# A change to a kernel

A Trainium2 kernel in raw Bass. Each change is traced through the code before it is run; then its result is given, and at the end why.

## The inputs

From the reference program:

~~~python
D_MODEL = 1024
BATCH = 1
SEQ = 256
DEPTH = 2
DEC_BATCH = 8
DEC_SEQ = 1
PAST_LEN = 1024
PAGE_SIZE = 128
N_POOL_LAYERS = (DEPTH + 1) // 2
N_NSA_LAYERS = DEPTH // 2
POOL_WINDOWS = (2, 4, 8, 16)
N_POOL_GROUPS = len(POOL_WINDOWS)
POOL_GROUP = D_MODEL // N_POOL_GROUPS
POOL_BUF = max(POOL_WINDOWS) - 1
N_HEADS = 16
HEAD_DIM = D_MODEL // N_HEADS
N_KV_HEADS = 4
GQA = N_HEADS // N_KV_HEADS
CMP_BLOCK = 32
SLC_BLOCK = 64
SLC_TOPK = 16
WINDOW = 512
Q_BLOCK = 64
N_BRANCH = 3
KV_W = N_KV_HEADS * HEAD_DIM
Q_W = N_HEADS * HEAD_DIM
NSA_IN_COLS = Q_W + 6 * KV_W + N_BRANCH * N_HEADS
FORCE_BONUS = 1000.0
D_FF = 3584
N_EXPERTS = 8
TOP_K = 2
EPS = 1e-6
NEG = -1e30
kernel_name = 'pool_nsa_hybrid_decode_step'
_drawn_inputs = setup_inputs
def setup_inputs(seed: int = 0) -> dict:
    key = jax.random.key(seed)
    k = jax.random.split(key, 24)
    f32 = jnp.float32
    n_pages = PAST_LEN // PAGE_SIZE
    n_used = DEC_BATCH * n_pages
    n_phys = n_used + n_used // 4
    win_buf = min(WINDOW, PAST_LEN)
    def nrm(kk, shape, s):
        return jax.random.normal(kk, shape, f32) * s
    page_table = jax.random.permutation(k[5], n_phys)[:n_used].astype(jnp.int32).reshape(DEC_BATCH, n_pages)
    return {
        'x_prompt': nrm(k[0], (BATCH, SEQ, D_MODEL), 1.0),
        'x_sample': nrm(k[1], (DEC_BATCH, DEC_SEQ, D_MODEL), 1.0),
        'state_pool': nrm(k[2], (N_POOL_LAYERS, DEC_BATCH, POOL_BUF, D_MODEL), 1.0),
        'cache_kv': nrm(k[3], (N_NSA_LAYERS, n_phys, PAGE_SIZE, 4, N_KV_HEADS, HEAD_DIM), 1.0),
        'state_win': nrm(k[4], (N_NSA_LAYERS, DEC_BATCH, win_buf, 2, N_KV_HEADS, HEAD_DIM), 1.0),
        'page_table': page_table,
        'norm_mix': 1.0 + nrm(k[6], (DEPTH, D_MODEL), 0.05),
        'w_pool': nrm(k[7], (N_POOL_LAYERS, N_POOL_GROUPS, POOL_GROUP, POOL_GROUP), POOL_GROUP ** -0.5),
        'pool_scale': 0.5 + nrm(k[8], (N_POOL_LAYERS, D_MODEL), 0.05),
        'w_nsa_in': nrm(k[9], (N_NSA_LAYERS, D_MODEL, NSA_IN_COLS), D_MODEL ** -0.5),
        'w_cmp_k': (1.0 + nrm(k[10], (N_NSA_LAYERS, CMP_BLOCK, N_KV_HEADS), 0.1)) / CMP_BLOCK,
        'w_cmp_v': (1.0 + nrm(k[11], (N_NSA_LAYERS, CMP_BLOCK, N_KV_HEADS), 0.1)) / CMP_BLOCK,
        'w_nsa_out': nrm(k[12], (N_NSA_LAYERS, Q_W, D_MODEL), Q_W ** -0.5),
        'norm_ffn': 1.0 + nrm(k[13], (DEPTH, D_MODEL), 0.05),
        'w_ffn_gate': nrm(k[14], (N_POOL_LAYERS, D_MODEL, D_FF), D_MODEL ** -0.5),
        'w_ffn_up': nrm(k[15], (N_POOL_LAYERS, D_MODEL, D_FF), D_MODEL ** -0.5),
        'w_ffn_down': nrm(k[16], (N_POOL_LAYERS, D_FF, D_MODEL), D_FF ** -0.5),
        'w_router': nrm(k[17], (N_NSA_LAYERS, D_MODEL, N_EXPERTS), D_MODEL ** -0.5),
        'w_moe_gate': nrm(k[18], (N_NSA_LAYERS, N_EXPERTS, D_MODEL, D_FF), D_MODEL ** -0.5),
        'w_moe_up': nrm(k[19], (N_NSA_LAYERS, N_EXPERTS, D_MODEL, D_FF), D_MODEL ** -0.5),
        'w_moe_down': nrm(k[20], (N_NSA_LAYERS, N_EXPERTS, D_FF, D_MODEL), D_FF ** -0.5),
        'norm_final': 1.0 + nrm(k[21], (D_MODEL,), 0.05),
    }
def setup_inputs(seed=0):
    import zlib
    import numpy as np
    out = dict(_drawn_inputs(seed))
    spreads = {}
    factors = {'w_cmp_k': 8.0, 'w_cmp_v': 6.163}
    for name, (base, spread) in spreads.items():
        noise = np.random.default_rng([zlib.crc32(name.encode()), seed]).standard_normal(out[name].shape)
        drawn = base * np.exp(spread * noise) if base else spread * noise
        out[name] = __import__('jax').numpy.asarray(drawn.astype(out[name].dtype))
    for name, factor in factors.items():
        out[name] = (out[name] * factor).astype(out[name].dtype)
    return out
~~~

## The kernel

This version passes the check below. Parts that the changes do not touch are left out, as marked.

~~~python
from contextlib import ExitStack
import numpy as np
import concourse.bass as bass
from concourse import mybir
F32 = mybir.dt.float32
I32 = mybir.dt.int32
ALU = mybir.AluOpType
ACT = mybir.ActivationFunctionType
AX = mybir.AxisListType.X
P = 128
D = 1024
NC = D // P
TP = 256
TS = 8
T = TP + TS
# ... lines 16 to 34 left out
NE = 8
# ... lines 36 to 40 left out
TT = T // 3
CT = 32
NT = 3
CAP = NT * CT
ITEM_TILES = (3, 2, 3, 2, 3, 2, 3, 3)
OFFSETS = (0, 64, 96, 160, 192, 256)
NR = len(OFFSETS)
NTC = 3
# ... lines 49 to 101 left out
class Steps:
    def __init__(self, eng, sem):
        self.eng, self.sem, self.n, self.per, self.it = eng, sem, 0, 0, None
    def __call__(self, ins):
        ins.then_inc(self.sem, 1)
        self.n += 1
    def settle(self):
        if self.it is None:
            self.eng.wait_ge(self.sem, self.n)
        else:
            self.eng.wait_ge(self.sem, self.it * self.per + self.n)
# ... lines 113 to 121 left out
def build(nc, x_prompt, x_sample, state_pool, cache_kv, state_win, page_table, norm_mix, w_pool, pool_scale,
# ... lines 123 to 127 left out
    with ctx:
        def sb(name, shape, dt=F32):
            return ctx.enter_context(nc.sbuf_tensor(name, shape, dt))
        def sem(name):
            return ctx.enter_context(nc.semaphore(name))
        mm = nc.tensor.matmul
        tr = nc.tensor.transpose
# ... lines 135 to 137 left out
        def K(name, rows=P):
            a, n = cols[name]
            return cst[0:rows, a:a + n]
        ident = K("ident")
        ones = K("ones")
        ring = sb("ring", [P, NSLOT, TILE])
        xT = sb("xT", [P, NC, T])
        hT = sb("hT", [P, NC, T])
        vec_rows = sb("vec_rows", [48, P])
        vecT = sb("vecT", [P, 6, NC])
        V_MIX0, V_MIX1, V_FFN0, V_FFN1, V_FINAL, V_POOL = range(6)
        router = sb("router", [P, NC, NE])
        w_gates = sb("w_gates", [P, NC, 48])
        rms = sb("rms", [P, T])
# ... lines 152 to 157 left out
        AR = 15800
        arena = sb("arena", [P, AR])
        banks = ctx.enter_context(nc.psum_tensor("banks", [P, 8, 512], F32))
# ... lines 161 to 174 left out
        sq = sq_f.rearrange("p (c t) -> p c t", c=NC)
# ... lines 176 to 181 left out
        (zkv_f, qT_f, qz_f, kvn_f, kvs, sc_s, sc_w, sc_c, gn_f, pcp_f, kcp_f, vcp_f, vcz_f, pcT, sm,
         sm16, gd_f, gdec, pn_f, spread, qa_f, kcz_f, pst_f) = carve(
            arena[:, :], 12 * T, 8 * T, 2048, 3072, 1536, PAST + 1, WIN + 1, NCMP_D, 3 * 48, 256, 16, 16,
            1024, 256, 16, 64, 48, 3, 2 * TS, 64, 2 * P, 4 * NCMP_P, 4 * 8)
        wq = [arena[:, 20 * T + 2048:20 * T + 2048 + TILE], ring[:, Q_SLOT0, :]]
        gz = rms
# ... lines 188 to 208 left out
        stage = [arena[:, 20 * T + 2048 + 2048 * k:20 * T + 2048 + 2048 * (k + 1)].rearrange("p (n c) -> p n c", n=4)
                 for k in range(3)]
        picked = arena[:, 4752:4752 + 512]
# ... lines 212 to 220 left out
        NEG_MAX, SUM, INV_SUM, WEIGHT = range(4)
# ... lines 222 to 226 left out
        (_, xn_f, xe_f, mh_f, msg_f, mhn_f, ynat, Pm_f, Gm_f, GT, lg_f, l2_f, eq_f, oh1_f, oh2_f, sel_f, gate_f,
         posx_f, gx_f, one, ovr, items_f, yout_f) = carve(
            arena[:, :], NC * T, NTC * D, NC * CAP, 2 * FS * CAP, 2 * FG, 2 * FG, D, NTC * CAP, NTC * CAP, T, 24, 24, 24,
            24, 24, 24, 24, NTC * NR * NE, NTC * NR * NE, 24, 296, 24, 3 * D)
        xn = xn_f.rearrange("p (j d) -> p j d", j=NTC)
        xe = xe_f.rearrange("p (c s) -> p c s", c=NC)
        mh = mh_f.rearrange("p (b n) -> p b n", b=2)
        msg = msg_f.rearrange("p (b n) -> p b n", b=2)
        mhn = mhn_f.rearrange("p (b n) -> p b n", b=2)
        Pm, Gm = (a.rearrange("p (j s) -> p j s", j=NTC) for a in (Pm_f, Gm_f))
        lg, l2, eq, oh1, oh2, sel, gate = (a.rearrange("p (j e) -> p j e", j=NTC)
                                           for a in (lg_f, l2_f, eq_f, oh1_f, oh2_f, sel_f, gate_f))
# ... lines 239 to 244 stand in the diff
        consts_in, vecs_in, xin, xsin, states_in, wpool_in, router_in, wgates_in, wcmp_in, pages_in = (
            sem(n) for n in ("consts_in", "vecs_in", "xin", "xsin", "states_in", "wpool_in", "router_in", "wgates_in",
                             "wcmp_in", "pages_in"))
        tile_in = [sem(f"tile_in{s}") for s in range(NSLOT)]
        kp_in = [sem(f"kp_in{i}") for i in range(NSLOT)]
        vb_in = [sem(f"vb_in{i}") for i in range(NSLOT)]
        stage_in = [sem(f"stage_in{i}") for i in range(3)]
        stored, rows_moved = sem("stored"), sem("rows_moved")
        xt_ps, xt_act, xt_dve, st_ps, st_sb, vec_ps, vec_sb, wkT_ps, wkT_sb, wb_ready = (
            sem(n) for n in ("xt_ps", "xt_act", "xt_dve", "st_ps", "st_sb", "vec_ps", "vec_sb", "wkT_ps", "wkT_sb",
                             "wb_ready"))
        sq_ready, ms_ready, rms_ready, h_ready = (sem(n) for n in ("sq_ready", "ms_ready", "rms_ready", "h_ready"))
        po_ps, po_sb, pooled, mixed, pool_added = (sem(n) for n in ("po_ps", "po_sb", "pooled", "mixed", "pool_added"))
        gu_ps, silu_done, hid_done, down_ps, ffn_added = (sem(n) for n in (
            "gu_ps", "silu_done", "hid_done", "down_ps", "ffn_added"))
        proj_ps, proj_act, proj_dve, nat_ps, nat_act, nat_dve, gates_ps, gate_e, gates_ready = (sem(n) for n in (
            "proj_ps", "proj_act", "proj_dve", "nat_ps", "nat_act", "nat_dve", "gates_ps", "gate_e", "gates_ready"))
        qz_zero, qz_ready, cp_ready, vcp_ps, vcp_sb, rep_ps, vcz_ready, cs_ps, cs_in, cs_exp, cs_w, pcT_ps, pcT_sb = (
            sem(n) for n in ("qz_zero", "qz_ready", "cp_ready", "vcp_ps", "vcp_sb", "rep_ps", "vcz_ready", "cs_ps",
                             "cs_in", "cs_exp", "cs_w", "pcT_ps", "pcT_sb"))
        kt_ps, kt_act, kt_dve, sc_done, comp_ps, comp_read, picked_all, xc_ps, kc_act, kc_dve, kc_used = (sem(n) for n in (
            "kt_ps", "kt_act", "kt_dve", "sc_done", "comp_ps", "comp_read", "picked_all", "xc_ps", "kc_act", "kc_dve", "kc_used"))
        dec_read, dec_max, dec_exp, imp_in, imp_ps, gd_ps, dprob = (sem(n) for n in (
            "dec_read", "dec_max", "dec_exp", "imp_in", "imp_ps", "gd_ps", "dprob"))
        ps_ps, ps_in, ps_max, ps_exp, pw_ready, pt_ps, pt_sb, pv_done, o_sb = (sem(n) for n in (
            "ps_ps", "ps_in", "ps_max", "ps_exp", "pw_ready", "pt_ps", "pt_sb", "pv_done", "o_sb"))
        vcn_ps, vcn_sb, pdt_ps, pdt_sb, od_ps, od_sb, wo_ps, wo_added = (sem(n) for n in (
            "vcn_ps", "vcn_sb", "pdt_ps", "pdt_sb", "od_ps", "od_sb", "wo_ps", "wo_added"))
        xn_ps, xn_act, xn_dve, lg_ps, top_gap, top_exp, sel_ready, pos_ps, table_ready = (sem(n) for n in (
            "xn_ps", "xn_act", "xn_dve", "lg_ps", "top_gap", "top_exp", "sel_ready", "pos_ps", "table_ready"))
        P_ready, G_ready, xe_ps, xe_sb, mgu_ps, msilu, mhid, mt_ps, mt_sb, mdn_ps = (sem(n) for n in (
            "P_ready", "G_ready", "xe_ps", "xe_sb", "mgu_ps", "msilu", "mhid", "mt_ps", "mt_sb", "mdn_ps"))
        gt_ps, gt_sb, yn_sb, so_ps, so_added, yt_ps, yt_act, yt_dve, y_stored = (sem(n) for n in (
# ... lines 278 to 283 stand in the diff
        Q_TILE0 = KV_TILE0 + 3
        O_TILE0 = Q_TILE0 + 2
        assert O_TILE0 + 2 == USES_BEFORE * NSLOT
        N_PROJ = 21
        ROUNDS = 12
        def slot_view(s, shape):
            if shape == "up":
                return ring[:, s, :].rearrange("p (c f) -> p c f", c=NC)
# ... lines 292 to 299 left out
        def ffn_tile(wg, wu, wd, j):
            g, kind = divmod(j, 3)
# ... lines 302 to 313 left out
        def _(sp):
# ... lines 315 to 351 left out
            for t in range(EXPERT_TILES + 5):
# ... lines 353 to 371 left out
                if t == 4:
                    sp.dma_start(router[:, :, :], w_router[0].rearrange("(c p) e -> p c e", p=P)).then_inc(router_in, 16)
# ... lines 374 to 483 left out
        def _(pe):
            def norm_sums(k):
                for c in range(NC):
                    pe.wait_ge(sq_ready, NC * k + c + 1)
                    last = mm(banks[:, 0, 0:T], ones, sq[:, c], start=(c == 0), stop=(c == NC - 1))
                last.then_inc(ms_ready, 1)
            def h_chunk(k, c):
                pe.wait_ge(h_ready, NC * k + c + 1)
            def keep_clock(n, bank):
                for _ in range(n):
                    mm(banks[:, bank, :], ones, cst[:, 0:512], start=True, stop=True)
# ... lines 495 to 497 left out
            for c in range(NC):
                for j in range(2):
                    tr(banks[:, c, j * P:(j + 1) * P], x_nat[:, j, c * P:(c + 1) * P], ident)
                tr(banks[:, c, TP:T], xs_nat[0:TS, c * P:(c + 1) * P], ident[0:TS, 0:TS]).then_inc(xt_ps, 1)
            pe.wait_ge(vecs_in, 6 * 16)
            pe.wait_ge(xt_dve, 3)
            tr(banks[:, 2, 0:48], vec_rows[:, :], ident[0:48, 0:48]).then_inc(vec_ps, 1)
# ... lines 505 to 645 left out
            mm(banks[:, 2, 0:KVW], K("blk_of", NCMP_P), vcn_p[0:NCMP_P, :], start=True, stop=True).then_inc(rep_ps, 1)
# ... lines 647 to 718 left out
            mm(banks[:, 6, 64:112], K("spread_b", TS), gn[0:TS, 2, :], start=True, stop=True).then_inc(gd_ps, 1)
# ... lines 720 to 727 left out
            mm(banks[:, 6, 0:NSLC_D], K("same_kv"), sm16[:, 0:NSLC_D], start=True, stop=True).then_inc(imp_ps, 1)
# ... lines 729 to 755 left out
            def prompt_values(pair):
# ... lines 757 to 762 left out
                for r, kind in enumerate((VS_, VW_)):
                    for t in range(i + 1):
                        for k2 in range(2):
# ... lines 766 to 768 left out
                            last = mm(banks[half, m % 2, i * P:(i + 1) * P], kvn[:, t, c0:c0 + HD],
                                      PT[:, (2 * pair + k2) % 4, at:at + P], start=False, stop=(r == 1 and t == i),
                                      skip_group_check=True)
                            if r == 1 and t == i:
                                last.then_inc(pv_done, 1)
            def decode_values(pair, quarter):
# ... lines 775 to 782 left out
                if quarter == 0:
                    for r, kind in enumerate((VS_, VW_)):
                        for x in range(2):
                            mm(outs[x], PnT[0:TS, r, hs[x]], kvs[0:TS, kind * KVW:(kind + 1) * KVW], start=(r == 0), stop=False)
                    for x, b in enumerate(both):
                        mm(outs[x], PcT[0:NCMP_D, hs[x]], vcn[b][0:NCMP_D, :], start=False, stop=False)
                for c in range(3 * quarter, 3 * quarter + 3):
                    for x, b in enumerate(both):
                        prob = PsT[:, c, hs[x]] if c < 8 else PwT[:, c - 8, hs[x]]
                        last = mm(outs[x], prob, vbuf[b][:, c * KVW:(c + 1) * KVW], start=False, stop=(c == 11))
                        if c == 11:
                            last.then_inc(od_ps, 1)
            def decode_outputs(pair):
                for b in (2 * pair, 2 * pair + 1):
                    pe.wait_ge(od_nat, 2 * pair + 2)
                    for a in range(2):
                        at = KVW + 32 * (b % 2) + NH * a
                        last = tr(banks[:, 6 + pair % 2, at:at + NH], odn[0:NH, b % 2, P * a:P * (a + 1)], ident[0:NH, 0:NH])
                    last.then_inc(odt_ps, 1)
            pe.wait_ge(pcT_sb, 1)
            for p in range(18):
                if p < 16:
                    prompt_scores(p)
                if p == 0:
                    keep_clock(7, 7)
                    pe.wait_ge(vcn_sb, 4)
                    pe.wait_ge(dprob, 1)
                    for c in range(8):
                        last = tr(banks[:, c // 4, (c % 4) * P:(c % 4 + 1) * P], sc_s[:, c * P:(c + 1) * P], ident)
                        if c % 4 == 3:
                            last.then_inc(pdt_ps, 1)
                    for c in range(4):
                        last = tr(banks[:, 2, c * P:(c + 1) * P], sc_w[:, c * P:(c + 1) * P], ident)
                    last.then_inc(pdt_ps, 1)
                    tr(banks[0:NCMP_D, 3, 0:P], sc_c, ident)
                    for r in range(2):
                        last = tr(banks[0:TS, 3, P * (r + 1):P * (r + 2)], pn[:, r, :], ident)
# ... lines 820 to 822 left out
                    decode_values((p - 1) // 4, (p - 1) % 4)
                    prompt_transposes(p - 1)
                if p >= 2:
                    prompt_values(p - 2)
                if p >= 5 and p % 4 == 1:
                    decode_outputs(p // 4 - 1)
            for c in range(2):
# ... lines 830 to 861 stand in the diff
                    mm(banks[0:TT, 6, 32 + NE * j:32 + NE * (j + 1)],
                       K("before", TT) if q == j else ones[0:TT, 0:TT], sel[0:TT, q], start=(q == 0), stop=(q == j))
            for q in range(NTC):
                last = mm(banks[:, 6, 64:64 + NE], ones[0:TT, :], sel[0:TT, q], start=(q == 0), stop=(q == NTC - 1))
            last.then_inc(pos_ps, 1)
            def gather(nt):
                cap = CT * nt
                for c in range(NC):
                    for j in range(NTC):
# ... lines 871 to 882 stand in the diff
                return slice(CT * q, CT * (q + 1)), slice(256 * (k // 4), 256 * (k // 4 + 1))
            def up_at(k):
                q = k % 4
                return slice(CT * q, CT * (q + 1)), slice(256 * (k // 4), 256 * (k // 4 + 1))
            def item_up(i, first, g, nt):
                if g == 0:
                    pe.wait_ge(xe_sb, i * 2 + 2)
# ... lines 890 to 898 left out
                for c in range(NC):
                    for n in range(4 * nt):
# ... lines 901 to 903 left out
                        t, h = divmod(k, 2)
                        rows, at = (gate_at, up_at)[kind](k)
                        last = mm(banks[rows, 2 * kind + g % 2, at], xe[:, c, CT * t:CT * (t + 1)],
                                  (wg, wu)[kind][:, c, 256 * h:256 * (h + 1)],
                                  start=(c == 0 and k < 4), stop=(c == NC - 1), skip_group_check=True)
                last.then_inc(mgu_ps, 1)
            def item_turn(i, first, g, nt):
# ... lines 911 to 913 left out
                for f in range(2):
                    last = tr(banks[:, 6 + g % 2, P * f:P * (f + 1)], mhn[:, g % 2, P * f:P * (f + 1)], ident)
                for f in range(2 * (nt - 2)):
                    last = tr(banks[:, 6 + g % 2, 256 + 64 * f:256 + 64 * (f + 1)],
                              mhn[0:64, g % 2, 256 + P * f:256 + P * (f + 1)], ident[0:64, 0:64])
                last.then_inc(mt_ps, 1)
            def hidden(g, q, t):
                h, f = divmod(q, 2)
                at = P * f + CT * (2 * t + h) if t < 2 else 256 + 64 * f + CT * h
                return mh[:, g % 2, at:at + CT]
            def item_down(i, first, g, nt):
# ... lines 925 to 929 left out
                for s in range(FS):
                    for n in range(4 * nt):
                        place, q = divmod(n, 4)
                        t, h = (q % 2, 2 * (q // 2) + place) if place < 2 else (2, (q + 2) % 4)
                        last = mm(banks[CT * q:CT * (q + 1), 4 + place // 2, 256 * (place % 2):256 * (place % 2 + 1)],
                                  hidden(g, s, t), w[:, s, 256 * h:256 * (h + 1)],
                                  start=(g == 0 and s == 0 and place != 1), stop=(g == NG - 1 and s == FS - 1),
                                  skip_group_check=True)
                last.then_inc(mdn_ps, 1)
            OUT_BANKS = (6, 7, 1, 3)
            def scatter(i, nt):
                pe.wait_ge(gt_sb, i + 1)
                pe.wait_ge(yn_sb, i + 1)
                for c in range(NC):
                    if c >= 4:
                        pe.wait_ge(so_added, i * NC + (NC + c - 3))
                    mm(banks[:, OUT_BANKS[c % 4], 0:T], ynat[0:CT * nt, c * P:(c + 1) * P], GT[0:CT * nt, :],
                       start=True, stop=True).then_inc(so_ps, 1)
            def item(i, first, nt, before, after):
                for g in range(NG):
                    item_up(i, first, g, nt)
                    if g:
                        item_down(i, first, g - 1, nt)
# ... lines 953 to 958 stand in the diff
                for j in range(NTC):
                    last = tr(banks[0:CT * nt, 7, j * TT:(j + 1) * TT], Gm[0:TT, j, 0:CT * nt], ident[0:TT, 0:TT])
                last.then_inc(gt_ps, 1)
                item_down(i, first, NG - 1, nt)
            for i in range(LOOP0):
                item(i, i == 0, ITEM_TILES[i], ITEM_TILES[i - 1], ITEM_TILES[i + 1])
            pe.wait_ge(table_ready, 1)
            count = pe.value_load(n_items[0:1, 0:1], min_val=NE, max_val=MAXI)
            with pe.Fori(LOOP0, count) as i:
                item(i, False, NT, NT, NT)
            scatter(count - 1, NT)
            norm_sums(4)
            keep_clock(6, 7)
            for w in (0, 2, 4, 1, 3, 5):
# ... lines 973 to 979 stand in the diff
        @block.scalar
        def _(act):
            fn = nc.scalar.activation
            def norm(k, added=None, base=0):
                for c in range(NC):
                    if added is None:
                        act.wait_ge(xt_act if c % 2 else xt_dve, c // 2 + 1)
                    else:
                        act.wait_ge(added, base + (c + 1))
                    fn(sq[:, c], xT[:, c], ACT.Square).then_inc(sq_ready, 1)
                act.wait_ge(ms_ready, k + 1)
                fn(rms[:, :], banks[:, 0, 0:T], ACT.Sqrt, bias=eps[:, 0:1], scale=1.0 / D).then_inc(rms_ready, 1)
            for c in range(1, NC, 2):
                act.wait_ge(xt_ps, c + 1)
                nc.scalar.copy(xT[:, c], banks[:, c, 0:T]).then_inc(xt_act, 1)
            act.wait_ge(eps_ready, 1)
            norm(0)
            for hf in range(2):
                act.wait_ge(st_ps, hf + 1)
                nc.scalar.copy(stT_f[:, 480 * hf:480 * (hf + 1)], banks[:, 1 + 2 * hf, 0:480]).then_inc(st_sb, 1)
            for hf in range(2):
                act.wait_ge(po_ps, hf + 1)
                nc.scalar.copy(pool_out[0:POOL_BUF + TS, 512 * hf:512 * (hf + 1)],
                               banks[0:POOL_BUF + TS, 5 + hf, :]).then_inc(po_sb, 1)
            norm(1, pool_added)
            for u in range(FS * NG):
# ... lines 1006 to 1008 left out
                fn(sg[:, u % 2], banks[:, u % 2, 0:T], ACT.Silu).then_inc(silu_done, 1)
            norm(2, ffn_added, NC * (NG - 1))
            for n in range(0, N_PROJ, 2):
                act.wait_ge(proj_ps, n + 1)
                if n < 12:
                    nc.scalar.copy(zkv[:, n], banks[:, n % 4, 0:T]).then_inc(proj_act, 1)
                elif n < 20:
                    nc.scalar.mul(qT[:, (n - 12) // GQA, (n - 12) % GQA], banks[:, n % 4, 0:T], SCALE).then_inc(proj_act, 1)
                else:
                    nc.scalar.copy(gz[0:48, :], banks[0:48, n % 4, 0:T]).then_inc(proj_act, 1)
            for w in range(0, 9, 2):
                act.wait_ge(nat_ps, w + 1)
                j, quad = divmod(w, 3)
                dst = kvn[:, j, 512 * quad:512 * (quad + 1)] if j < 2 else kvs[0:TS, 512 * quad:512 * (quad + 1)]
                nc.scalar.copy(dst, banks[0:(P if j < 2 else TS), 4 + w % 4, :]).then_inc(nat_act, 1)
            act.wait_ge(gates_ps, 1)
            fn(gn[:, 0:2], banks[:, 5, 0:96].rearrange("p (j n) -> p j n", j=2), ACT.Exp, scale=-1.0)
            fn(gn[0:TS, 2], banks[0:TS, 5, 96:144], ACT.Exp, scale=-1.0).then_inc(gate_e, 1)
            act.wait_ge(xc_ps, 1)
            for dst, x in ((kcT, 0), (vcT, 1)):
                for hf in range(2):
                    v = banks[HD * hf:HD * (hf + 1), 0, :].rearrange("p (b n s a k) -> p b a n s k", b=4, n=16, s=2, a=2)
                    for k2 in range(2):
                        nc.scalar.copy(dst[HD * k2:HD * (k2 + 1), 0:4, :, 16 * hf:16 * (hf + 1)], v[:, :, :, :, x, k2]
                                       ).then_inc(kc_act, 1)
            for r in range(ROUNDS):
                for i in (0, 2):
# ... lines 1036 to 1038 left out
                    nc.scalar.copy(KT[:, r % 2, i], banks[:, 4 + i, :]).then_inc(kt_act, 1)
                if r == 4:
                    act.wait_ge(cs_in, 1)
                    fn(pcp_f, pcp_f, ACT.Exp).then_inc(cs_exp, 1)
            act.wait_ge(pcT_ps, 1)
            nc.scalar.copy(pcT, banks[:, 7, 0:TP]).then_inc(pcT_sb, 1)
            act.wait_ge(dec_max, 1)
            fn(sc_c, sc_c, ACT.Exp, bias=sm[:, 0:1], accum_out=sm[:, 3:4]).then_inc(dec_exp, 1)
            for q in range(4):
                act.wait_ge(vcn_ps, q + 1)
                nc.scalar.copy(ring[0:NCMP_D, q // 2, 3072 + 512 * (q % 2):3072 + 512 * (q % 2 + 1)],
                               banks[0:NCMP_D, q, :]).then_inc(vcn_sb, 1)
            act.wait_ge(dec_max, 2)
            fn(sc_s, sc_s, ACT.Exp, bias=sm[:, 1:2], accum_out=sm[:, 4:5])
            fn(sc_w, sc_w, ACT.Exp, bias=sm[:, 2:3], accum_out=sm[:, 5:6]).then_inc(dec_exp, 1)
            for q, dst in enumerate((PsT_f[:, 0:512], PsT_f[:, 512:1024], PwT_f)):
                act.wait_ge(pdt_ps, q + 1)
                nc.scalar.copy(dst, banks[:, q, :]).then_inc(pdt_sb, 1)
            act.wait_ge(pdt_ps, 4)
            nc.scalar.copy(PcT[0:NCMP_D, :], banks[0:NCMP_D, 3, 0:P]).then_inc(pdt_sb, 1)
            nc.scalar.copy(PnT_f[0:TS, :], banks[0:TS, 3, P:3 * P]).then_inc(pdt_sb, 1)
            for p in range(18):
                if p < 16:
                    width = P * (p % 2 + 1)
                    for n in (2 * p, 2 * p + 1):
                        act.wait_ge(ps_max, n + 1)
                        for r in range(2):
                            last = fn(PR[:, n % 4, r, 0:width], PR[:, n % 4, r, 0:width], ACT.Exp,
                                      bias=pst[:, n % 4, NEG_MAX, r:r + 1], accum_out=pst[:, n % 4, SUM, r:r + 1])
                        last.then_inc(ps_exp, 1)
                if 1 <= p < 17:
                    width = 2 * P * ((p - 1) % 2 + 1)
                    for q in (2 * p - 2, 2 * p - 1):
                        act.wait_ge(pt_ps, q + 1)
                        if q >= 4:
                            act.wait_ge(pv_done, q - 3)
                        nc.scalar.copy(PT[:, q % 4, 0:width], banks[:, 2 + q % 2, 0:width]).then_inc(pt_sb, 1)
                if p >= 4 and p % 4 == 0:
                    for b in (p // 2 - 2, p // 2 - 1):
                        rows = slice(32 * (b % 2), 32 * (b % 2) + NH)
                        act.wait_ge(od_ps, b + 1)
# ... lines 1080 to 1089 stand in the diff
                cap = CT * nt
                for hf in range(2):
                    nc.scalar.copy(xe[:, 4 * hf:4 * hf + 4, 0:cap],
                                   banks[:, 1 + 2 * hf, 0:4 * cap].rearrange("p (c s) -> p c s", c=4)).then_inc(xe_sb, 1)
            act.wait_ge(xe_ps, 1)
            xe_copies(ITEM_TILES[0])
            def turned(i, first, g, nt):
# ... lines 1097 to 1101 left out
                nc.scalar.copy(mh[:, g % 2, 0:FS * CT * nt], banks[:, 6 + g % 2, 0:FS * CT * nt]).then_inc(mt_sb, 1)
            def item(i, first, nt, after):
                for g in range(NG):
# ... lines 1105 to 1109 left out
                    fn(msg[64:128, g % 2, 0:256], banks[0:64, g % 2, 0:256], ACT.Silu).then_inc(msilu, 1)
                    fn(msg[0:64, g % 2, 0:256 * (nt - 1)], banks[64:128, g % 2, 0:256 * (nt - 1)], ACT.Silu).then_inc(msilu, 1)
                    turned(i, first, g, nt)
                act.wait_ge(xe_ps, i + 2)
                xe_copies(after)
                act.wait_ge(mdn_ps, i * NG + NG)
                for hf in range(2):
                    last = nc.scalar.copy(ynat[0:64, 512 * hf:512 * (hf + 1)], banks[64 * hf:64 * (hf + 1), 4, :])
                if nt == 3:
                    for h in range(4):
                        q = (h + 2) % 4
                        last = nc.scalar.copy(ynat[64:96, 256 * h:256 * (h + 1)], banks[CT * q:CT * (q + 1), 5, 0:256])
                last.then_inc(yn_sb, 1)
            for i in range(LOOP0):
                item(i, i == 0, ITEM_TILES[i], ITEM_TILES[i + 1])
            act.wait_ge(table_ready, 1)
            count = act.value_load(n_items[0:1, 0:1], min_val=NE, max_val=MAXI)
            with act.Fori(LOOP0, count) as i:
                item(i, False, NT, NT)
            norm(4, so_added, count * NC)
            for w in range(0, 6, 2):
                act.wait_ge(yt_ps, w // 2 + 1)
                rows = P if w < 4 else TS
                nc.scalar.copy(yout[0:rows, w // 2, 0:512], banks[0:rows, w, :]).then_inc(yt_act, 1)
        @block.vector
        def _(dve):
            V = nc.vector
            tt, ts, stt, red = V.tensor_tensor, V.tensor_scalar, V.scalar_tensor_tensor, V.tensor_reduce
            step = Steps(dve, dve_steps)
            def norm(k, v):
                dve.wait_ge(rms_ready, k + 1)
                step(V.reciprocal(rstd[:, :], rms[:, :]))
                step.settle()
                for c in range(NC):
                    stt(hT[:, c], xT[:, c], vecT[:, v, c:c + 1], rstd[:, :], ALU.mult, ALU.mult).then_inc(h_ready, 1)
            V.memset(eps[:, :], EPS).then_inc(eps_ready, 1)
            for c in range(0, NC, 2):
                dve.wait_ge(xt_ps, c + 1)
                V.tensor_copy(xT[:, c], banks[:, c, 0:T]).then_inc(xt_dve, 1)
            dve.wait_ge(vec_ps, 1)
            V.tensor_copy(vecT[:, :, :].rearrange("p v c -> p (v c)"), banks[:, 2, 0:48]).then_inc(vec_sb, 1)
# ... lines 1151 to 1155 left out
            dve.wait_ge(ms_ready, 1)
# ... lines 1157 to 1163 left out
            for g, (s, w) in enumerate(zip((s2, s4[:, 0:2], s8[:, 0:2], s16), POOL_WINDOWS)):
# ... lines 1165 to 1174 left out
                stt(pl[:, cs, TP:T], ssum, 1.0 / w, hT[:, cs, TP:T], ALU.mult, ALU.subtract).then_inc(pooled, 1)
# ... lines 1176 to 1183 left out
            def dense_adds(g):
                for d in range(NC):
# ... lines 1186 to 1189 left out
                    tt(xT[:, d], banks[:, 4 + u % 3, 0:T], xT[:, d], ALU.add).then_inc(ffn_added, 1)
            def pick_own(m):
# ... lines 1192 to 1194 left out
                tt(picked.rearrange("p (x d) -> p x d", x=8), banks[:, 7, :].rearrange("p (x d) -> p x d", x=8),
                   bc(K("own_sk"), 2, HD), ALU.mult).then_inc(comp_read, 1)
                dve.wait_ge(comp_read, m + 1)
                red(cmp_rows[:, m], picked.rearrange("p (x d) -> p d x", x=8), AX, ALU.add).then_inc(picked_all, 1)
            for g in range(NG + 1):
                if g == 1:
                    dve.wait_ge(wkT_ps, 1)
                    V.tensor_copy(wkT[:, :, :, :].rearrange("p a s c -> p (a s c)"), banks[:, 4, 0:128]).then_inc(wkT_sb, 1)
# ... lines 1203 to 1221 left out
            def order_queries(q):
# ... lines 1223 to 1227 left out
                for k2 in range(2):
                    V.tensor_copy(dst[:, :, :, k2, :], src[:, :, k2]).then_inc(wq_ready, 1)
            dve.wait_ge(qz_zero, 3)
            def compress_prompt():
# ... lines 1232 to 1242 left out
                for k2 in range(2):
                    half = slice(HD * k2, HD * (k2 + 1))
                    red(kcz[half, :, k2], sc_s[half, 0:2 * TP].rearrange("p (a n c) -> p a n c", a=2, n=NCMP_P), AX,
                        ALU.add).then_inc(cp_ready, 1)
            order_queries(0)
            for n in range(1, N_PROJ, 2):
# ... lines 1249 to 1253 left out
                if n < 12:
                    V.tensor_copy(zkv[:, n], banks[:, n % 4, 0:T]).then_inc(proj_dve, 1)
# ... lines 1256 to 1259 left out
            V.tensor_copy(vcn_p[0:NCMP_P, :], banks[0:NCMP_P, 7, 0:KVW]).then_inc(vcp_sb, 1)
            for w in range(1, 9, 2):
# ... lines 1262 to 1264 left out
                V.tensor_copy(dst, banks[0:(P if j < 2 else TS), 4 + w % 4, :]).then_inc(nat_dve, 1)
# ... lines 1266 to 1282 left out
            V.reciprocal(gn[0:TS, 2], gn[0:TS, 2]).then_inc(gates_ready, 1)
            pc3 = pcp_f.rearrange("p (x n) -> p x n", n=NCMP_P)
            def compressed_softmax():
# ... lines 1286 to 1295 left out
                tt(pc3, pc3, bc(spread[:, 0:32], 2, NCMP_P), ALU.subtract).then_inc(cs_in, 1)
# ... lines 1297 to 1328 left out
            for r in range(ROUNDS):
                for i in (1, 3):
# ... lines 1331 to 1333 left out
                    V.tensor_copy(KT[:, r % 2, i], banks[:, 4 + i, :]).then_inc(kt_dve, 1)
# ... lines 1335 to 1368 left out
            stt(sc_c, K("dist_c"), slope, banks[:, 3, 32:32 + NCMP_D], ALU.mult, ALU.add).then_inc(dec_read, 1)
# ... lines 1370 to 1382 left out
            red(sm16[:, 0:NSLC_D], sc_c.rearrange("p (j r) -> p j r", r=SLC // CMP), AX, ALU.add).then_inc(imp_in, 1)
# ... lines 1384 to 1388 left out
            step(stt(sm16[:, 32:48], sm16[:, 16:32], sm[:, 7:8], K("order"), ALU.is_equal, ALU.mult))
# ... lines 1390 to 1392 left out
            step(ts(sm16[:, 48:64], sm16[:, 32:48], sm[:, 8:9], NEG, ALU.is_equal, ALU.mult))
            step.settle()
            s3 = sc_s[:, 0:PAST].rearrange("p (j t) -> p j t", t=SLC)
            step(tt(s3, s3, bc(sm16[:, 48:64], 2, SLC), ALU.add))
# ... lines 1397 to 1402 left out
            step(V.reciprocal(sm[:, 9:11], sm[:, 4:6]))
# ... lines 1404 to 1406 left out
            step(ts(sc_c, sc_c, gdec[:, 0:1], None, ALU.mult))
            step(ts(sc_s, sc_s, sm[:, 11:12], None, ALU.mult))
            step(ts(sc_w, sc_w, sm[:, 12:13], None, ALU.mult))
            step.settle()
            step(ts(pn[:, 0, :], K("is_b"), sc_s[:, PAST:PAST + 1], None, ALU.mult))
            ts(pn[:, 1, :], K("is_b"), sc_w[:, WIN:WIN + 1], None, ALU.mult).then_inc(dprob, 1)
            def prompt_weights(n):
# ... lines 1414 to 1417 left out
                step(V.reciprocal(pst[:, o, INV_SUM], pst[:, o, SUM]))
# ... lines 1419 to 1424 left out
            for p in range(18):
# ... lines 1426 to 1431 left out
                if p >= 3 and p % 2 == 1:
                    m = (p - 3) // 2
                    dve.wait_ge(pv_done, 4 * m + 4)
                    V.tensor_copy(hT[:, m, 0:TP], banks[:, m % 2, 0:TP]).then_inc(o_sb, 1)
                if p >= 5 and p % 4 == 1:
                    for b in (p // 2 - 2, p // 2 - 1):
                        dve.wait_ge(odt_ps, 2 * (b // 2) + 2)
                        for k2 in range(2):
                            half = slice(HD * k2, HD * (k2 + 1))
                            at = KVW + 32 * (b % 2)
                            v = banks[half, 6 + (b // 2) % 2, at:at + 48].rearrange("p (a x) -> p a x", a=2)
                            last = V.tensor_copy(hT[half, :, TP + b].rearrange("p (a g) -> p a g", a=2),
                                                 v[:, :, GQA * k2:GQA * (k2 + 1)])
# ... lines 1445 to 1458 stand in the diff
                m = top[:, 3 * r:3 * r + 3]
                step(red(m, src[R], AX, ALU.max))
                step.settle()
                step(tt(eq[R], src[R], bc(m, 2, NE), ALU.is_equal))
                step.settle()
                step(tt(eq[R], eq[R], order3, ALU.mult))
                step.settle()
                step(red(top[:, 9:12], eq[R], AX, ALU.max))
                step.settle()
                step(tt(oh[R], eq[R], bc(top[:, 9:12], 2, NE), ALU.is_equal))
                step.settle()
                if r == 0:
                    step(stt(l2[R], oh1[R], NEG, lg[R], ALU.mult, ALU.add))
# ... lines 1472 to 1482 stand in the diff
            step(V.reciprocal(top[:, 15:18], top[:, 12:15]))
            step.settle()
            step(tt(top[:, 18:21], top[:, 15:18], top[:, 6:9], ALU.mult))
            step(tt(oh1[R], oh1[R], bc(top[:, 15:18], 2, NE), ALU.mult))
            step.settle()
            step(tt(oh2[R], oh2[R], bc(top[:, 18:21], 2, NE), ALU.mult))
            step.settle()
            for r in range(NR):
                step(tt(gx[R, :, r], oh1[R], oh2[R], ALU.add))
            dve.wait_ge(pos_ps, 1)
            step(stt(l2[R], banks[R, 6, 32:32 + NTC * NE].rearrange("p (j e) -> p j e", j=NTC), 1.0, sel[R], ALU.add,
                     ALU.mult))
            step.settle()
            for r in range(NR):
                step(ts(posx[R, :, r], l2[R], -1.0 - OFFSETS[r], None, ALU.add))
            step.settle()
            def places(code, nt):
                cap = CT * nt
# ... lines 1501 to 1507 stand in the diff
            rows5 = picks.rearrange("o (r e) -> o r e", r=NR - 1)
            step(V.tensor_copy(cnt, banks[0:1, 6, 64:64 + NE]))
            step(V.memset(items_f[0:1, :], 0.0))
            step.settle()
            step(stt(key, cnt, float(NE), K("key_add", 1), ALU.mult, ALU.add))
            step(tt(over.rearrange("o (r e) -> o r e", r=NR - 1), bc(cnt, 1, NR - 1),
                    K("over_min", 1).rearrange("o (r e) -> o r e", r=NR - 1), ALU.is_gt))
            step.settle()
            step(V.max(rank, key))
            step.settle()
            pair = turn8.rearrange("o (x t) -> o x t", t=2)
            step(V.tensor_copy(pair[:, :, 0], rank[:, 0:4]))
            step(V.tensor_copy(pair[:, 0:3, 1], rank[:, 5:8]))
            step(V.tensor_copy(turn8[:, 7:8], rank[:, 4:5]))
            step(ts(rows5[:, 0::2], bc(key, 1, 3), rank[:, 5:6], None, ALU.is_le))
            step(ts(rows5[:, 1::2], bc(key, 1, 2), rank[:, 5:6], None, ALU.is_gt))
            step.settle()
            step(tt(same, bc(turn8, 2, NE), bc(key, 1, NE), ALU.is_equal))
            step(tt(flags, over, picks, ALU.mult))
            step.settle()
            step(tt(same, same, bc(K("e_index", 1), 1, NE), ALU.mult))
            step(tt(codes, flags, K("over_code", 1), ALU.mult))
            step(red(ovr[0:1, 256:257], flags, AX, ALU.add))
            step.settle()
            step(red(items_f[0:1, 0:NE], same, AX, ALU.add))
            step(V.max(items_f[0:1, NE:2 * NE], codes))
            step(ts(ovr[0:1, 257:258], ovr[0:1, 256:257], float(NE), None, ALU.add))
            step.settle()
            V.tensor_copy(items[0:1, :], items_f[0:1, 0:MAXI + 1]).then_inc(so_added, NC)
            dve.wait_ge(so_added, NC)
            V.tensor_copy(n_items[0:1, :], ovr[0:1, 257:258]).then_inc(table_ready, 1)
            dve.wait_ge(table_ready, 1)
            step.settle()
            def code_of(i):
                return dve.value_load(items[0:1, i:i + 1] if isinstance(i, int) else items[0:1, bass.ds(i, 1)],
                                      min_val=0, max_val=NR * NE - 1)
            def weighted_places(code, nt):
                cap = CT * nt
                for j in range(NTC):
# ... lines 1547 to 1552 stand in the diff
                    tt(xT[:, c], banks[:, (6, 7, 1, 3)[c % 4], 0:T], xT[:, c], ALU.add).then_inc(so_added, 1)
            def item(i, first, nt, after):
                for g in range(NG):
                    dve.wait_ge(msilu, i * (2 * NG) + 2 * (g + 1))
                    if g >= 2:
                        dve.wait_ge(mt_ps, i * NG + (g - 1))
                    dve.wait_ge(mgu_ps, i * NG + (g + 1))
                    tt(mhn[64:128, g % 2, 0:256], msg[64:128, g % 2, 0:256], banks[64:128, 2 + g % 2, 0:256], ALU.mult).then_inc(mhid, 1)
# ... lines 1561 to 1566 left out
                    if g == 1:
                        places(code_of(i + 1), after)
                dve.wait_ge(gt_ps, i + 1)
                V.tensor_copy(GT[0:CT * nt, :], banks[0:CT * nt, 7, 0:T]).then_inc(gt_sb, 1)
            for i in range(LOOP0):
                item(i, i == 0, ITEM_TILES[i], ITEM_TILES[i + 1])
            count = dve.value_load(n_items[0:1, 0:1], min_val=NE, max_val=MAXI)
# ... lines 1574 to 1577 left out
            norm(4, V_FINAL)
            for w in range(1, 6, 2):
                dve.wait_ge(yt_ps, 3 + w // 2 + 1)
                rows = P if w < 4 else TS
                V.tensor_copy(yout[0:rows, w // 2, 512:1024], banks[0:rows, w, :]).then_inc(yt_dve, 1)
# ... lines 1583 to 1585 left out
OUTPUTS = [(1, TP, D), (TS, 1, D), (1, 1, POOL_BUF, D), (1, TS, POOL_BUF, D), (1, 1, TP, 4, NKV, HD),
# ... lines 1587 to 1604 left out
~~~

## The check

Each version is built for the chip and then run in the instruction-level simulator with its race detector on. The run must end, and the outputs must be finite and agree with the reference within bounds. A version can fail by a data race, a semaphore race, a deadlock, NaN or inf, wrong values, a read of memory that it has not written, or a refusal by the build. The simulator fills memory that was never written with NaN and refuses most reads of bytes that still belong to an earlier tile.

## Change 1, to the kernel above

~~~diff
--- before.py
+++ after.py
@@ -239,6 +239,8 @@
         posx, gx = (a.rearrange("p (j r e) -> p j r e", j=NTC, r=NR) for a in (posx_f, gx_f))
         posc, gxc = (a.rearrange("p (j c) -> p j c", j=NTC) for a in (posx_f, gx_f))
         yout = yout_f.rearrange("p (j d) -> p j d", j=3)
+        xw = arena[:, 5184:5184 + NC * T].rearrange("p (c t) -> p c t", c=NC)
+        rs3 = sb("rs3", [P, NTC])
         items = sb("items", [1, MAXI + 1], I32)
         n_items = sb("n_items", [1, 1], I32)
         eps = sb("eps", [P, 1])
@@ -278,6 +280,7 @@
             "gt_ps", "gt_sb", "yn_sb", "so_ps", "so_added", "yt_ps", "yt_act", "yt_dve",
             "y_stored"))
         od_nat, odt_ps = sem("od_nat"), sem("odt_ps")
+        xw_ready, rt_ps, rs_ready, xn_norm = sem("xw_ready"), sem("rt_ps"), sem("rs_ready"), sem("xn_norm")
         ident_in = sem("ident_in")
         dve_steps, eps_ready, wq_ready = sem("dve_steps"), sem("eps_ready"), sem("wq_ready")
         KV_TILE0 = EXPERT_TILES
@@ -830,32 +833,42 @@
                 wait_tile(pe, O_TILE0 + c)
             pe.wait_ge(od_sb, TS)
             pe.wait_ge(o_sb, 8)
+            def after_out(c):
+                pe.wait_ge(xw_ready, c + 1)
+                if c == 0:
+                    pe.wait_ge(router_in, 16)
+                for j in range(NTC):
+                    last = mm(banks[0:TT, 7, NE * j:NE * (j + 1)], xw[:, c, j * TT:(j + 1) * TT], router[:, c, :],
+                              start=(c == 0 and j == 0), stop=(c == NC - 1), skip_group_check=True)
+                if c == NC - 1:
+                    last.then_inc(lg_ps, 1)
+                pe.wait_ge(sq_ready, NC * 3 + c + 1)
+                last = mm(banks[:, 0, 0:T], ones, sq[:, c], start=(c == 0), stop=(c == NC - 1))
+                if c == NC - 1:
+                    last.then_inc(ms_ready, 1)
+                if c == 4:
+                    pe.wait_ge(xn_act, 3)
+                for j in range(NTC):
+                    last = tr(banks[0:TT, 1 + j, (c % 4) * P:(c % 4 + 1) * P], xw[:, c, j * TT:(j + 1) * TT], ident)
+                if c % 4 == 3:
+                    last.then_inc(xn_ps, 1)
             for c in range(NC):
-                if c >= 4:
-                    pe.wait_ge(wo_added, c - 3)
+                if c >= 3:
+                    pe.wait_ge(wo_added, c - 2)
                 for m in range(8):
                     a, g = divmod(m, GQA)
-                    last = mm(banks[:, 4 + c % 4, 0:T],
+                    last = mm(banks[:, 4 + c % 3, 0:T],
                               slot_view((O_TILE0 + a) % NSLOT, "down")[:, g, c * P:(c + 1) * P], hT[:, m],
                               start=(m == 0), stop=(m == 7))
                 last.then_inc(wo_ps, 1)
-            norm_sums(3)
-            pe.wait_ge(wo_added, 7)
-            keep_clock(5, 6)
-            for c in range(NC):
-                h_chunk(3, c)
-            pe.wait_ge(router_in, 16)
+                if c:
+                    after_out(c - 1)
+            after_out(NC - 1)
+            pe.wait_ge(rms_ready, 4)
             for j in range(NTC):
-                for c in range(NC):
-                    last = mm(banks[0:TT, 6, NE * j:NE * (j + 1)], hT[:, c, j * TT:(j + 1) * TT], router[:, c, :],
-                              start=(c == 0), stop=(c == NC - 1))
-            last.then_inc(lg_ps, 1)
-            for w in range(6):
-                j, hf = divmod(w, 2)
-                for c in range(4):
-                    last = tr(banks[0:TT, w, c * P:(c + 1) * P], hT[:, 4 * hf + c, j * TT:(j + 1) * TT], ident)
-                last.then_inc(xn_ps, 1)
-            keep_clock(2, 7)
+                last = tr(banks[0:TT, 0, j * P:(j + 1) * P], rms[:, j * TT:(j + 1) * TT], ident)
+            last.then_inc(rt_ps, 1)
+            keep_clock(2, 4)
             pe.wait_ge(sel_ready, 1)
             for j in range(NTC):
                 for q in range(j + 1):
@@ -871,12 +884,11 @@
                         last = mm(banks[:, 1 + 2 * (c // 4), (c % 4) * cap:(c % 4 + 1) * cap],
                                   xn[0:TT, j, c * P:(c + 1) * P], Pm[0:TT, j, 0:cap], start=(j == 0), stop=(j == NTC - 1))
                 last.then_inc(xe_ps, 1)
-            keep_clock(4, 7)
-            pe.wait_ge(xn_act, 3)
-            pe.wait_ge(xn_dve, 3)
+            keep_clock(2, 4)
+            pe.wait_ge(xn_act, 5)
+            pe.wait_ge(xn_dve, 1)
             pe.wait_ge(P_ready, 1)
             gather(ITEM_TILES[0])
-            keep_clock(3, 7)
             mm(banks[:, 7, :], ones, cst[:, 0:512], start=True, stop=True).then_inc(so_ps, NC)
             def gate_at(k):
                 q = (k + 2) % 4
@@ -953,6 +965,7 @@
                     elif not first:
                         scatter(i - 1, before)
                     item_turn(i, first, g, nt)
+                pe.wait_ge(xn_norm, NTC)
                 pe.wait_ge(P_ready, i + 2)
                 gather(after)
                 pe.wait_ge(G_ready, i + 1)
@@ -973,7 +986,7 @@
                 j, hf = divmod(w, 2)
                 rows = P if j < 2 else TS
                 if j == 0:
-                    h_chunk(4, 4 * hf + 3)
+                    h_chunk(3, 4 * hf + 3)
                 for c in range(4):
                     last = tr(banks[0:rows, w, c * P:(c + 1) * P], hT[:, 4 * hf + c, j * P:j * P + rows], ident)
                 last.then_inc(yt_ps, 1)
@@ -1080,10 +1093,20 @@
                         if b >= 2:
                             act.wait_ge(odt_ps, b - 1)
                         nc.scalar.copy(odn[0:NH, b % 2, :], banks[rows, 6 + (b // 2) % 2, 0:KVW]).then_inc(od_nat, 1)
-            norm(3, wo_added)
-            for w in range(0, 6, 2):
-                act.wait_ge(xn_ps, w + 1)
-                nc.scalar.copy(xn[0:TT, w // 2, 0:512], banks[0:TT, w, :]).then_inc(xn_act, 1)
+            def rows_out(hf, j):
+                nc.scalar.copy(xn[0:TT, j, 512 * hf:512 * (hf + 1)], banks[0:TT, 1 + j, :]).then_inc(xn_act, 1)
+            for c in range(NC):
+                act.wait_ge(wo_added, c + 1)
+                fn(sq[:, c], xT[:, c], ACT.Square).then_inc(sq_ready, 1)
+                if c == 5:
+                    act.wait_ge(xn_ps, 1)
+                    for j in range(NTC):
+                        rows_out(0, j)
+            act.wait_ge(ms_ready, 4)
+            fn(rms[:, :], banks[:, 0, 0:T], ACT.Sqrt, bias=eps[:, 0:1], scale=1.0 / D).then_inc(rms_ready, 1)
+            act.wait_ge(xn_ps, 2)
+            for j in range(2):
+                rows_out(1, j)
             act.wait_ge(top_gap, 1)
             fn(one[0:TT, 6:9], one[0:TT, 6:9], ACT.Exp).then_inc(top_exp, 1)
             def xe_copies(nt):
@@ -1445,14 +1468,14 @@
                         last.then_inc(od_sb, 1)
             for c in range(NC):
                 dve.wait_ge(wo_ps, c + 1)
-                tt(xT[:, c], banks[:, 4 + c % 4, 0:T], xT[:, c], ALU.add).then_inc(wo_added, 1)
-            dve.wait_ge(wo_added, NC)
-            norm(3, V_FFN1)
+                tt(xT[:, c], banks[:, 4 + c % 3, 0:T], xT[:, c], ALU.add).then_inc(wo_added, 1)
+                dve.wait_ge(wo_added, c + 1)
+                ts(xw[:, c], xT[:, c], vecT[:, V_FFN1, c:c + 1], None, ALU.mult).then_inc(xw_ready, 1)
             R = slice(0, TT)
             top = one[R]
             dve.wait_ge(stored, 16 * 9)
             dve.wait_ge(lg_ps, 1)
-            step(V.tensor_copy(lg[R], banks[R, 6, 0:NTC * NE].rearrange("p (j e) -> p j e", j=NTC)))
+            step(V.tensor_copy(lg[R], banks[R, 7, 0:NTC * NE].rearrange("p (j e) -> p j e", j=NTC)))
             step.settle()
             order3 = bc(K("e_order", TT), 1, NTC)
             for r, (src, oh) in enumerate(((lg, oh1), (l2, oh2))):
@@ -1472,11 +1495,14 @@
                     step.settle()
             step(tt(sel[R], oh1[R], oh2[R], ALU.add))
             step.settle()
-            tt(top[:, 6:9], top[:, 3:6], top[:, 0:3], ALU.subtract).then_inc(top_gap, 1)
+            step(tt(top[:, 6:9], top[:, 3:6], top[:, 0:3], ALU.subtract))
             V.tensor_copy(sel[R], sel[R]).then_inc(sel_ready, 1)
-            for w in range(1, 6, 2):
-                dve.wait_ge(xn_ps, w + 1)
-                V.tensor_copy(xn[0:TT, w // 2, 512:1024], banks[0:TT, w, :]).then_inc(xn_dve, 1)
+            dve.wait_ge(rt_ps, 1)
+            step(V.reciprocal(rs3[R, :], banks[R, 0, 0:NTC * P].rearrange("p (j x) -> p j x", j=NTC)[:, :, 0]))
+            step.settle()
+            tt(top[:, 6:9], top[:, 6:9], rs3[R, :], ALU.mult).then_inc(top_gap, 1)
+            dve.wait_ge(xn_ps, 2)
+            V.tensor_copy(xn[0:TT, 2, 512:1024], banks[0:TT, 3, :]).then_inc(xn_dve, 1)
             dve.wait_ge(top_exp, 1)
             step(ts(top[:, 12:15], top[:, 6:9], 1.0, None, ALU.add))
             step.settle()
@@ -1501,7 +1527,10 @@
                 for j in range(NTC):
                     last = ts(Pm[R, j, 0:cap], K("iota_s", TT)[:, 0:cap], posc[R, j, bass.ds(code, 1)], None, ALU.is_equal)
                 last.then_inc(P_ready, 1)
-            places(0, ITEM_TILES[0])
+            for j in range(NTC):
+                last = ts(Pm[R, j, 0:CT * ITEM_TILES[0]], K("iota_s", TT)[:, 0:CT * ITEM_TILES[0]], posc[R, j, 0:1], rs3[R, j:j + 1],
+                          ALU.is_equal, ALU.mult)
+            last.then_inc(P_ready, 1)
             cnt, key, rank, turn8 = (ovr[0:1, 8 * n:8 * n + 8] for n in range(4))
             same = ovr[0:1, 32:96].rearrange("o (i e) -> o i e", i=NE)
             picks, over, flags, codes = (ovr[0:1, 96 + 40 * n:136 + 40 * n] for n in range(4))
@@ -1547,6 +1576,9 @@
                     last = ts(Gm[R, j, 0:cap], K("iota_s", TT)[:, 0:cap], posc[R, j, bass.ds(code, 1)],
                               gxc[R, j, bass.ds(code, 1)], ALU.is_equal, ALU.mult)
                 last.then_inc(G_ready, 1)
+            dve.wait_ge(xe_ps, 1)
+            for j in range(NTC):
+                ts(xn[R, j], xn[R, j], rs3[R, j:j + 1], None, ALU.mult).then_inc(xn_norm, 1)
             def scattered(i):
                 for c in range(NC):
                     dve.wait_ge(so_ps, i * NC + (NC + c + 1))
~~~

### Trace

1. Diff inventory, in order.
- `xw`, a view of arena 5184..7296; `rs3`, a new [128,3] tensor.
- Semaphores `xw_ready, rt_ps, rs_ready, xn_norm`.
- PE: `after_out` (banks 7, 0, 1 to 3); output matmuls on banks 4 to 6; `rms` transposes into bank 0; `keep_clock` moved to bank 4.
- PE: waits `xn_act` 5 and `xn_dve` 1; `xn_norm` wait in `item`; `h_chunk(3, ...)` at the tail.
- ACT: squares interleaved with `rows_out`, then Sqrt and two more copies.
- DVE: adds on three banks, `xw` products, `norm(3)` gone, logits from bank 7, `rs3`, gap scaling, one `xn` copy.
- DVE: first `Pm` multiplied by `rs3`; later `xn` scaled in place.

2. Arena. NC*T = 2112, so `xn` is 2112..5184, `xe` 5184..5952, and `mh` starts at 5952. `xw` ends at 7296, below the attention carve's `kvn` at 20*264+2048 = 7328. Does `xw` destroy live attention data? It covers the tail of `qT` and most of `qz`, which PE reads before the output matmuls. DVE writes `xw` only after `wo_ps` 1, and the Trainium skill's tensor engine page says matmuls complete in program order. The prompt outputs and decode outputs were also waited for (`o_sb` 8, `od_sb` 8).
The wait on `stored` comes after `xw`. The names shown in 5184..7296 are query buffers, while `kvn` and `kvs` lie above 7328. Lines 188 to 208 are left out; no printed store reads there.

3. Does `xe`, `mh` or `msg` overwrite `xw` early? ACT writes `xe` after `xe_ps` 1, and PE issues that gather after every `xw` read. `msg` needs later matmuls. `xn` ends exactly where `xw` begins.

4. Output banks. c=0,1,2 use 4,5,6. At c=3 bank 4 needs add 0: `wo_added` >= 1. At c=7 bank 5 needs add 4: `wo_added` >= 5. Both match `c - 2`. `keep_clock(2, 4)` follows `after_out(7)`, whose `xw_ready` 8 implies every add is finished.

5. Entry to banks 7 and 0 to 3. The last decode pair uses bank 7; its ACT reads precede `od_nat` and its DVE reads precede `od_sb` 8. Banks 0 and 1 are read for `o_sb`, waited at 8. Banks 2 and 3 held probability transposes copied to `PT`; PE consumed those copies in `prompt_values`, whose exact wait is omitted but whose data dependence is unchanged.

6. Logits. At c=0, j=0 has start; j=1,2 do not. The start clears bank 7 over the quadrants of 88 partitions, so columns 8..23 are overwritten first and accumulate for c=1..7. No other PE write enters bank 7 until `.then_inc(so_ps, NC)`, after `sel_ready`, hence after DVE copied the logits. The sums in bank 0 form their own group, and transposes have their own banks.

7. Can the new chain lock? PE runs output c=5, then `after_out(4)`. It waits for `xn_act` 3. ACT gets there after square 5, needing `wo_added` 6, which needs only `wo_ps` 6, already issued. ACT then needs `xn_ps` 1, from `after_out(3)`, earlier in PE order. From ACT, `after_out(3)` needs square 3 only. At c=7 the add needs ACT's square 5 and its three copies, which ACT makes before square 6. No cycle.

8. Transpose banks. c=0..3 fill 128-column quarters of banks 1,2,3; ACT copies all three before PE overwrites them at c=4. After `xn_ps` 2 ACT copies banks 1 and 2, DVE bank 3. That gives `xn_act` 3+2=5 and `xn_dve` 1, exactly the gather's waits. All six half-rows of `xn` are filled.

9. `rms`. ACT reads bank 0 after `ms_ready` 4 and raises `rms_ready` to 4; PE then transposes 88-column slices into bank 0 as [88,128]. Every partition of `rms` is equal through `ones`, so column 0 of each block is the token's value. DVE waits `rt_ps` and reads columns 0, 128, 256. Could item 0 write bank 0 during that read? PE first needs `xn_dve` 1, issued after DVE's `step.settle()`, so no.

10. Router arithmetic. `lg` lacks the positive per-token factor, so both maxima choose the same experts. The gap is stepped, settled together with the reciprocal, and multiplied by `rs3` before Exp. Top-two weights are therefore correct. `top_gap` is raised by that final product, so ACT sees the scaled value.

11. First gather. `Pm` = (iota equals position) times `rs3`, giving normalised `xe`. Both scalars are fp32 [88,1] operands, and `posx` and `rs3` are settled. Later gathers use an unscaled `Pm` with scaled `xn`. Could gather 0 see scaled rows? DVE waits `xe_ps` 1, which gather 0 must finish first. Could gather 1 see unscaled rows? PE waits `xn_norm` 3, the sum of three unit increments. For a middle item and the last loop trip the count stays 3 and is already met.

12. Does DVE's `xe_ps` wait lock? Gather 0 needs `P_ready` 1 and the copies, all earlier on DVE or on ACT. ACT's exp needs `top_gap`, and that needs `rt_ps`, which PE raises before waiting for `sel_ready`. The chain is acyclic. In-place scaling is ordered behind ACT's `xn` writes through PE's waits and `xe_ps`.

13. Shifted counts. Removing `norm(3, V_FFN1)` drops eight `h_ready` increments; norms 0 to 2 give 24, the final norm 32. `h_chunk(3, 3)` waits 28 and `h_chunk(3, 7)` waits 32, correct. `sq_ready` still reaches 32 before `norm_sums(4)`, `ms_ready` reaches 5, and `rms_ready` 5. SP's waits are partly omitted; no printed one uses `h_ready`.

14. Moved reads and removed waits. `router_in` is waited at c=0; its DMA is issued at t=4 of the tile loop, before the output tiles. `vecT` was written long before by DVE. `xw` is computed after `wo_added` c+1, so the same-engine read of `xT` is ordered. ACT's square and DVE's product both only read `xT`. Each new semaphore is raised by one engine; `rs_ready` is unused. `rs3` adds 12 bytes per partition.

15. Weighing. No fault is established. The riskiest access is the in-place scaling of `xn` between two gathers, closed on one side by `dve.wait_ge(xe_ps, 1)` and on the other by `pe.wait_ge(xn_norm, NTC)`. The early `xw` write over attention storage is next, with a small remainder in omitted lines. The forecast is a pass.

Verdict before the run: it passes the check (chance of passing: 87 in 100).

### Result

The version passed the check. It also gave the right result on a Trainium2 chip.

## Why change 1 passed

A near version failed with a data race:

~~~text
RaceCondition: Single-core race (core 0)
WRITE(arena) without proper synchronization with prior op READ(arena) that updates stored to 64, but this WRITE only waited on stored >= 48. The prior op is SDMA packets on SWDGE queue 0 (qPoolDynamic) engines 0,1,2,3,4,5,6,7,8,9,10,11,12,13,14,15 (#13 on engine 0).
Prior Instruction I-3964 :  PL DMACopy wait:S[nat_dve]>=4 out=[dt.float32@out_4_set:[[1024, 128], [1, 1024]]] in=[dt.float32@arena_set+7328:[[15800, 128], [1, 1024]]] queue=qPoolDynamic mode=Copy oob_is_err=True cce_op=AluOpType.bypass single_packet=False ant_dge_precooked=False  update:S[stored]+=16
[cut]
~~~

From that version to this one:

~~~diff
--- before.py
+++ after.py
@@ -240,5 +240,5 @@
         posc, gxc = (a.rearrange("p (j c) -> p j c", j=NTC) for a in (posx_f, gx_f))
         yout = yout_f.rearrange("p (j d) -> p j d", j=3)
-        xw = arena[:, 20 * T:28 * T].rearrange("p (c t) -> p c t", c=NC)
+        xw = arena[:, 5184:5184 + NC * T].rearrange("p (c t) -> p c t", c=NC)
         rs3 = sb("rs3", [P, NTC])
         items = sb("items", [1, MAXI + 1], I32)
~~~

`xw` is written by DVE before `dve.wait_ge(stored, 16 * 9)`, while Pool's stores of the key and value rows may still be reading the arena. What keeps it right is the placement `xw = arena[:, 5184:5184 + NC * T]`: with `NC * T` = 2112 it covers columns 5184 to 7295. `kvn` starts at 20*264 + 2048 = 7328, so 32 columns lie between. The columns taken are the last 96 of `qT` and 2016 of the 2048 of `qz`.

The near version used `20 * T:28 * T`, columns 5280 to 7391, which cover the first 64 columns of `kvn`. I-3964 reads `arena_set+7328`, 1024 columns on 128 partitions, and raises `stored` to 64; the write had waited only for 48. The message as printed does not name the writer. Likely it is the `xw[:, c]` product at c = 7, whose columns are 7128 to 7391; chunk 6 ends at 7127.

The deciding rule comes from the message and from the DMA page of the Trainium skill: a DMA's accesses are known to be over once its semaphore has its full count. Columns disjoint from those that the DMA reads need no such wait. The chip run of this version was right; the near version on a chip is not run.

The trace in hindsight. The forecast was right. Step 2 decided it: it ended `xw` at 7296 and put `kvn` at 7328, and noted that the wait on `stored` comes after `xw`. It did not say that the margin is 32 columns.

One sentence of step 2 is false: the names shown in 5184..7296 are not all query buffers. `picked = arena[:, 4752:4752 + 512]` ends at 5263, so it shares 80 columns with `xw`. The printed code writes and reads `picked` only on DVE, in `pick_own`, DVE's later `step.settle()` waits on its own increments cover those accesses before `xw` is written, and the race message does not concern it, so the forecast stands. Step 2 also rested in part on left-out lines for other views and stores, step 5 on the omitted wait in `prompt_values`, and step 13 on partly omitted SP waits.

The result settles for this version the doubt of step 15 about the early write over attention storage, and the lock questions of steps 7 and 12.

To carry over. When a change puts a new view over arena storage and writes it before the wait on outgoing stores, compute both ends of the view against the start and the end of every buffer those stores read. A single last chunk reaching past the boundary is enough for a race.
